# Half-slot w2 weight loads at the start and end of the expert stream, with the ring semaphore counts adjusted

A Trainium2 kernel in raw Bass, reviewed for correctness before it was run.

## The reference

~~~python
import jax, jax.numpy as jnp
from jax import lax
import numpy as np
D_MODEL = 1024
BATCH = 1
SEQ = 256
DEPTH = 1
DEC_BATCH = 8
DEC_SEQ = 1
PAST_LEN = 2048
PAGE_SIZE = 128
D_CONV = D_MODEL // 2
CONV_GROUPS = 4
CONV_WIDTH = 3
D_REC = D_MODEL // 2
N_REC_HEADS = 4
HEAD_K = D_REC // N_REC_HEADS
HEAD_V = D_REC // N_REC_HEADS
D_MIX = D_CONV + D_REC
CHUNK = 64
N_META = 16
N_EXPERTS = 32
TOP_K = 4
D_FF = D_MODEL
SWIGLU_LIMIT = 7.0
SWIGLU_ALPHA = 1.702
EPS = 1e-5
SPLIT_SIZES = (D_CONV, D_CONV, D_CONV, D_REC, D_REC, D_REC, D_REC)
SPLIT_POINTS = tuple(int(p) for p in np.cumsum(SPLIT_SIZES)[:-1])
D_IN = sum(SPLIT_SIZES)
kernel_name = "hymba_conv_hgrn2_moe_step"
def _rmsnorm(x, g):
    xf = x.astype(jnp.float32)
    out = xf * lax.rsqrt(jnp.mean(xf * xf, axis=-1, keepdims=True) + EPS)
    return (out * g.astype(jnp.float32)).astype(x.dtype)
def _gla_chunk(S0, q, k, v, logf):
    b = jnp.cumsum(logf.astype(jnp.float32), axis=2)
    C = q.shape[2]
    causal = jnp.tril(jnp.ones((C, C), dtype=bool))
    diff = b[:, :, :, None, :] - b[:, :, None, :, :]
    decay = jnp.exp(jnp.where(causal[:, :, None], diff, -jnp.inf))
    scores = jnp.einsum('bhtk,bhsk,bhtsk->bhts', q, k, decay)
    o = (jnp.einsum('bhts,bhsv->bhtv', scores, v)
         + jnp.einsum('bhtk,bhkv->bhtv', q * jnp.exp(b), S0))
    b_last = b[:, :, -1:, :]
    S_new = (jnp.exp(b_last[:, :, 0, :])[..., None] * S0
             + jnp.einsum('bhsk,bhsv->bhkv', k * jnp.exp(b_last - b), v))
    return S_new.astype(S0.dtype), o.astype(q.dtype)
def _gla_scan(S0, q, k, v, logf, chunk):
    Bn, H, T, _ = q.shape
    n = T // chunk
    def split(a):
        return jnp.moveaxis(a.reshape(Bn, H, n, chunk, a.shape[-1]), 2, 0)
    def step(S, xs):
        return _gla_chunk(S, *xs)
    S, o = lax.scan(step, S0, (split(q), split(k), split(v), split(logf)))
    return S, jnp.moveaxis(o, 0, 2).reshape(Bn, H, T, -1)
def _token_mixers(u, conv_buf, S0, conv_w, lb, rec_gain, segments):
    Bn, T, _ = u.shape
    bg, cg, hv, q, fx, iv, og = jnp.split(u, SPLIT_POINTS, axis=-1)
    bx = bg * hv
    xp = jnp.concatenate([conv_buf.astype(bx.dtype), bx], axis=1)
    conv = sum(conv_w[j] * xp[:, j:j + T] for j in range(CONV_WIDTH))
    y_conv = cg * conv
    new_buf = xp[:, T:]
    f = lb.astype(u.dtype) + (1 - lb.astype(u.dtype)) * jax.nn.sigmoid(fx)
    logf = jnp.log(f)
    kk = 1 - f
    def heads(a, d):
        return a.reshape(Bn, T, N_REC_HEADS, d).transpose(0, 2, 1, 3)
    qh, kh, vh, lfh = heads(q, HEAD_K), heads(kk, HEAD_K), heads(iv, HEAD_V), heads(logf, HEAD_K)
    S = S0
    outs = []
    start = 0
    for length, chunk in segments:
        sl = slice(start, start + length)
        S, o = _gla_scan(S, qh[:, :, sl], kh[:, :, sl], vh[:, :, sl], lfh[:, :, sl], chunk)
        outs.append(o)
        start += length
    o = jnp.concatenate(outs, axis=2)
    of = o.astype(jnp.float32)
    o = (of * lax.rsqrt(jnp.mean(of * of, axis=-1, keepdims=True) + EPS)).astype(u.dtype)
    o = o.transpose(0, 2, 1, 3).reshape(Bn, T, D_REC)
    y_rec = o * rec_gain * jax.nn.silu(og)
    return jnp.concatenate([y_conv, y_rec], axis=-1), new_buf, S
def _moe(x, router_w, router_b, w1, b1, w2, b2):
    logits = x.astype(jnp.float32) @ router_w.astype(jnp.float32) + router_b.astype(jnp.float32)
    top_logits, top_idx = lax.top_k(logits, TOP_K)
    gates = jax.nn.softmax(top_logits, axis=-1)
    combine = jnp.einsum('tk,tke->te', gates,
                         jax.nn.one_hot(top_idx, N_EXPERTS, dtype=jnp.float32)).astype(x.dtype)
    out = jnp.zeros_like(x)
    for e in range(N_EXPERTS):
        a = x @ w1[e] + b1[e]
        glu = jnp.minimum(a[:, ::2], SWIGLU_LIMIT)
        lin = jnp.clip(a[:, 1::2], -SWIGLU_LIMIT, SWIGLU_LIMIT)
        act = glu * jax.nn.sigmoid(SWIGLU_ALPHA * glu) * (lin + 1)
        out = out + combine[:, e:e + 1] * (act @ w2[e] + b2[e])
    return out
def setup_inputs(seed: int = 0) -> dict:
    key = jax.random.key(seed)
    ks = jax.random.split(key, 20)
    f32 = jnp.float32
    nrm = lambda k, shape, s: jax.random.normal(k, shape, f32) * s
    return {
        "x_prompt": nrm(ks[0], (BATCH, SEQ, D_MODEL), 1.0),
        "x_sample": nrm(ks[1], (DEC_BATCH, DEC_SEQ, D_MODEL), 1.0),
        "state_conv": nrm(ks[2], (DEPTH, DEC_BATCH, CONV_WIDTH - 1, D_CONV), 1.0),
        "state_rec": nrm(ks[3], (DEPTH, DEC_BATCH, N_REC_HEADS, HEAD_K, HEAD_V), 0.5),
        "meta_tokens": nrm(ks[4], (N_META, D_MODEL), 1.0),
        "norm_mix": 1.0 + nrm(ks[5], (DEPTH, D_MODEL), 0.02),
        "w_in": nrm(ks[6], (DEPTH, D_MODEL, D_IN), D_MODEL ** -0.5),
        "conv_w": nrm(ks[7], (DEPTH, CONV_WIDTH, D_CONV), CONV_WIDTH ** -0.5),
        "rec_lower_bound": nrm(ks[8], (DEPTH + 1, D_REC), 0.1),
        "rec_norm": 1.0 + nrm(ks[9], (DEPTH, D_REC), 0.02),
        "w_out": nrm(ks[10], (DEPTH, D_MIX, D_MODEL), D_MIX ** -0.5),
        "norm_ffn": 1.0 + nrm(ks[11], (DEPTH, D_MODEL), 0.02),
        "router_w": nrm(ks[12], (DEPTH, D_MODEL, N_EXPERTS), D_MODEL ** -0.5),
        "router_b": nrm(ks[13], (DEPTH, N_EXPERTS), 0.01),
        "expert_w1": nrm(ks[14], (DEPTH, N_EXPERTS, D_MODEL, 2 * D_FF), D_MODEL ** -0.5),
        "expert_b1": nrm(ks[15], (DEPTH, N_EXPERTS, 2 * D_FF), 0.01),
        "expert_w2": nrm(ks[16], (DEPTH, N_EXPERTS, D_FF, D_MODEL), D_FF ** -0.5),
        "expert_b2": nrm(ks[17], (DEPTH, N_EXPERTS, D_MODEL), 0.01),
        "norm_final": 1.0 + nrm(ks[18], (D_MODEL,), 0.02),
    }
def reference(x_prompt, x_sample, state_conv, state_rec, meta_tokens, norm_mix, w_in,
              conv_w, rec_lower_bound, rec_norm, w_out, norm_ffn, router_w, router_b,
              expert_w1, expert_b1, expert_w2, expert_b2, norm_final):
    Bp = x_prompt.shape[0]
    meta = jnp.broadcast_to(meta_tokens.astype(x_prompt.dtype), (Bp, N_META, D_MODEL))
    h_p = jnp.concatenate([meta, x_prompt], axis=1)
    h_s = x_sample
    lb_all = jnp.cumsum(jax.nn.softmax(rec_lower_bound.astype(jnp.float32), axis=0), axis=0)
    conv_p_l, rec_p_l, conv_s_l, rec_s_l = [], [], [], []
    for l in range(DEPTH):
        Lp = h_p.shape[1]
        Bs, Ls = h_s.shape[0], h_s.shape[1]
        n_p = Bp * Lp
        tok = jnp.concatenate([h_p.reshape(-1, D_MODEL), h_s.reshape(-1, D_MODEL)], axis=0)
        u = _rmsnorm(tok, norm_mix[l]) @ w_in[l]
        u_p = u[:n_p].reshape(Bp, Lp, D_IN)
        u_s = u[n_p:].reshape(Bs, Ls, D_IN)
        zero_buf = jnp.zeros((Bp, CONV_WIDTH - 1, D_CONV), u.dtype)
        zero_S = jnp.zeros((Bp, N_REC_HEADS, HEAD_K, HEAD_V), u.dtype)
        y_p, cb_p, S_p = _token_mixers(u_p, zero_buf, zero_S, conv_w[l], lb_all[l], rec_norm[l],
                                       ((N_META, N_META), (Lp - N_META, CHUNK)))
        y_s, cb_s, S_s = _token_mixers(u_s, state_conv[l], state_rec[l], conv_w[l], lb_all[l],
                                       rec_norm[l], ((Ls, Ls),))
        conv_p_l.append(cb_p)
        rec_p_l.append(S_p)
        conv_s_l.append(cb_s)
        rec_s_l.append(S_s)
        mix = jnp.concatenate([y_p.reshape(-1, D_MIX), y_s.reshape(-1, D_MIX)], axis=0) @ w_out[l]
        h_p = h_p + mix[:n_p].reshape(Bp, Lp, D_MODEL)
        h_s = h_s + mix[n_p:].reshape(Bs, Ls, D_MODEL)
        if l == DEPTH - 1:
            h_p = h_p[:, N_META:]
        n_p = h_p.shape[0] * h_p.shape[1]
        tok = jnp.concatenate([h_p.reshape(-1, D_MODEL), h_s.reshape(-1, D_MODEL)], axis=0)
        ff = _moe(_rmsnorm(tok, norm_ffn[l]), router_w[l], router_b[l],
                  expert_w1[l], expert_b1[l], expert_w2[l], expert_b2[l])
        h_p = h_p + ff[:n_p].reshape(h_p.shape)
        h_s = h_s + ff[n_p:].reshape(h_s.shape)
    y_prompt = _rmsnorm(h_p, norm_final)
    y_sample = _rmsnorm(h_s, norm_final)
    new_conv_prompt = jnp.stack(conv_p_l, axis=0)
    new_rec_prompt = jnp.stack(rec_p_l, axis=0)
    new_conv_sample = jnp.stack(conv_s_l, axis=0)
    new_rec_sample = jnp.stack(rec_s_l, axis=0)
    return (y_prompt, y_sample, new_conv_prompt, new_rec_prompt, new_conv_sample, new_rec_sample)
_drawn_inputs = setup_inputs
def setup_inputs(seed=0):
    import zlib
    import numpy as np
    out = dict(_drawn_inputs(seed))
    spreads = {}
    factors = {'rec_norm': 2.934,
     'expert_b1': 8.0,
     'expert_b2': 8.0,
     'norm_final': 8.447,
     'router_b': 3.802}
    for name, (base, spread) in spreads.items():
        noise = np.random.default_rng([zlib.crc32(name.encode()), seed]).standard_normal(out[name].shape)
        drawn = base * np.exp(spread * noise) if base else spread * noise
        out[name] = __import__('jax').numpy.asarray(drawn.astype(out[name].dtype))
    for name, factor in factors.items():
        out[name] = (out[name] * factor).astype(out[name].dtype)
    return out
~~~

## The kernel before

This version passed the check below.

Parts that the change does not touch are left out, as marked.

~~~python
import concourse.bass as bass
from concourse import mybir
from contextlib import ExitStack
F32 = mybir.dt.float32
BF16 = mybir.dt.bfloat16
U32 = mybir.dt.uint32
I32 = mybir.dt.int32
ALU = mybir.AluOpType
ACT = mybir.ActivationFunctionType
AX = mybir.AxisListType
P = 128
D = 1024
KT = D // P
HALF = D // 2
NS, NM, NP = 8, 16, 256
S0C, P0C = 0, NS + NM
TOK = NS + NM + NP
NT = NP + NS
HEADS = 4
E = 32
TOPK = 4
CAP = 64
PASSES = -(-NT // CAP)
PAIRS = E // 2
SLOTS = 8
LOADS = 12
LEVELS = 7
EPS = 1e-5
LIMIT = 7.0
ALPHA = 1.702
BG, CG, HV, QG, FX, IV, OG = range(7)
ORDER = [2, 0, 1]
TILE_COL = [P0C, P0C + P, 0]
TILE_ROWS = [P, P, NS + NM]
WIDE = [4 * P, 4 * P, P]
def bcast(ap, shape):
    return ap.to_broadcast(shape)
def build_step(nc, x_prompt, x_sample, state_conv, state_rec, meta_tokens, norm_mix, w_in, conv_w,
# ... lines 39 to 42 left out
    with ctx:
        def sem(name):
            return ctx.enter_context(nc.semaphore(name))
        ring = ctx.enter_context(nc.sbuf_tensor("ring", [P, SLOTS, 4096], F32))
        ARENA = 23450
        mem = ctx.enter_context(nc.sbuf_tensor("mem", [P, ARENA], F32))
# ... lines 49 to 108 left out
        hssq_left, hbias = small[:, 126:127], small[:, 127:128]
        hi = ring[:, 6, :]
        lo = ring[:, 4, :]
        x3 = cut(hi[:, 0:3072], D)
        xn3 = cut(lo[:, 0:3072], D)
# ... lines 114 to 119 left out
        N_ALL = 8 * P + HEADS * NM
# ... lines 121 to 139 left out
        H_AT = [0, P + NS, P]
# ... lines 141 to 164 left out
            return ap.rearrange("p (a j) -> p a j", a=2)
        def part_cols(t):
            at = (t % 2) * HALF + (t // 2) * P
            return slice(at, at + P)
        hn_hi_mid_lo = [halves_of(from_(qC, 1536)), halves_of(from_(yT, 1536)), halves_of(from_(b1_raw, 1536))]
        oh5 = from_(bx, 2 * 192, 1024).bitcast(BF16).rearrange("p (k i e s) -> p k i e s", k=2, i=3, e=2)
        ohg5 = from_(b1_raw, 2 * 384, 1536).rearrange("p (k i e s) -> p k i e s", k=2, i=3, e=2)
        ohgT = route[:, 1464:1464 + NT]
        late = from_(lb2, HALF, 512)
        xgT4 = from_(xT, 2 * D).rearrange("p (k t s) -> p k t s", k=2, t=KT)
        glu, sig, lin = [from_(vtok, D, D * n) for n in range(3)]
        actT3 = cut(sig, P)
        ysb = from_(qhat, D)
        sel4 = from_(qS, 128)[0:96, :].bitcast(BF16).rearrange("p (k e s) -> p k e s", k=2, e=2)
        gfin = from_(bx, D)
        fin3 = cut(from_(glu, 3 * D), D)
        late0 = from_(xT, HALF)[0:NS, :]
        ps = ctx.enter_context(nc.psum_tensor("ps", [P, 8, 512], F32))
        psA = ps[:, 0:4, :].rearrange("p a n -> p (a n)")
        psY = ps[:, 4:6, :].rearrange("p a n -> p (a n)")
        x_in = [sem(f"x_in{i}") for i in range(3)]
        gain_in, crow_in, s0_in, const_in, xres_in, gffn_in, b2_in, gfin_in = [
            sem(n) for n in ("gain_in", "crow_in", "s0_in", "const_in", "xres_in",
                             "gffn_in", "b2_in", "gfin_in")]
        win_in = [sem(f"win_in{g}") for g in range(7)]
        wout_in = [sem(f"wout_in{g}") for g in range(2)]
        ring_in = [sem(f"ring_in{t}") for t in range(SLOTS)]
        b1_in = sem("b1_in")
        out_done, state_out, rec_out, conv_out = [
            sem(n) for n in ("out_done", "state_out", "rec_out", "conv_out")]
        pool_const, pool_link, dve_link = [sem(n) for n in ("pool_const", "pool_link", "dve_link")]
        ident_sb, own_sb, fS_sb, s0f_sb, mixc_ps = [
            sem(n) for n in ("ident_sb", "own_sb", "fS_sb", "s0f_sb", "mixc_ps")]
        gains_ps, gains_sb, x_sq, rstd_x, xn_sb, xT_ps, xT_act, xT_dve = [
            sem(n) for n in ("gains_ps", "gains_sb", "x_sq", "rstd_x", "xn_sb", "xT_ps", "xT_act", "xT_dve")]
        lb_sub, lb_exp = [sem(n) for n in ("lb_sub", "lb_exp")]
        fx_ps, fx_exp, f_sb, logf_sb, kk_sb, iv_ps, v_sb, q_ps, q_sb, og_ps, og_exp, sog_sb = [
            sem(n) for n in ("fx_ps", "fx_exp", "f_sb", "logf_sb", "kk_sb", "iv_ps", "v_sb", "q_ps", "q_sb",
                             "og_ps", "og_exp", "sog_sb")]
        sums_sb, diff_sb, exp_sb, wl_sb, score_ps, score_sb, decay_sb, decay_exp, khat_sb, khatT_ps, khatT_sb, qhat_sb = [
            sem(n) for n in ("sums_sb", "diff_sb", "exp_sb", "wl_sb", "score_ps", "score_sb", "decay_sb", "decay_exp",
                             "khat_sb", "khatT_ps", "khatT_sb", "qhat_sb")]
        bg_ps, bg_sb, hv_ps, bx_sb, cg_ps, conv_sb, yconv_sb, nconv_sb, ncrow_ps = [
            sem(n) for n in ("bg_ps", "bg_sb", "hv_ps", "bx_sb", "cg_ps", "conv_sb", "yconv_sb", "nconv_sb",
                             "ncrow_ps")]
        state_ps, state_sb, o_ps, osq_sb, oss_sb, yrec_sb, yT_ps, yTrec_sb, hs_sb = [
            sem(n) for n in ("state_ps", "state_sb", "o_ps", "osq_sb", "oss_sb", "yrec_sb", "yT_ps",
                             "yTrec_sb", "hs_sb")]
        vdiag_sb, outer_ps, snew_sb, os_ps, os_sb = [
            sem(n) for n in ("vdiag_sb", "outer_ps", "snew_sb", "os_ps", "os_sb")]
        mix_ps, h_sb, h_sq, hrstd_act, hrec_sb, hT_ps, hT_act, hT_dve, logitT_ps = [
            sem(n) for n in ("mix_ps", "h_sb", "h_sq", "hrstd_act", "hrec_sb", "hT_ps", "hT_act", "hT_dve",
                             "logitT_ps")]
        hi_sb, mid_sb, rest_sb, lo_sb, pool_parts, router_sc = [
            sem(n) for n in ("hi_sb", "mid_sb", "rest_sb", "lo_sb", "pool_parts", "router_sc")]
        logit_ps, gate_sub, gate_exp, member_sb, pos_ps, count_ps, combT_ps, combT_sb = [
            sem(n) for n in ("logit_ps", "gate_sub", "gate_exp", "member_sb", "pos_ps",
                             "count_ps", "combT_ps", "combT_sb")]
        comb_sb, max_sb, oh0_sb, xgT0_dve = [sem(n) for n in ("comb_sb", "max_sb", "oh0_sb", "xgT0_dve")]
        pos_moved, oh_sb, ohg_sb, xgT_ps, xgT_sb, ohgT_ps, ohgT_sb, b1_sb = [
            sem(n) for n in ("pos_moved", "oh_sb", "ohg_sb", "xgT_ps", "xgT_sb", "ohgT_ps", "ohgT_sb",
                             "b1_sb")]
        a_ps, w_used, glu_sb, sig_sb, lin_sb, gl_sb, act_sb, actT_ps, actT_sb, y_sb = [
            sem(n) for n in ("a_ps", "w_used", "glu_sb", "sig_sb", "lin_sb", "gl_sb", "act_sb",
                             "actT_ps", "actT_sb", "y_sb")]
        rows_ps, added, late_sb, fin_sb, route_const = [
            sem(n) for n in ("rows_ps", "added", "late_sb", "fin_sb", "route_const")]
        b_ps, end_ps, end_added, fsq_sb, fbias_sb, frt_sb, stored = [
            sem(n) for n in ("b_ps", "end_ps", "end_added", "fsq_sb", "fbias_sb", "frt_sb", "stored")]
        STEPS = [(c, l) for c in range(2) for l in range(LEVELS)]
        SCORES = []
        for s, (c, l) in enumerate(STEPS):
            SCORES += ([("diag", c)] if l == 0 else []) + [("level", s)]
        ROUNDS = [[(0, 0), (1, 0), (2, 0)], [(3, 0), (0, 1), (1, 1)], [(2, 1), (3, 1)]]
        OUTER_BANKS = [0, 1, 4]
        PIECES = [("khat", 0)] + [("score", s) for s in range(3)] + [("outer", 0)] + [("score", s) for s in range(3, 6)]
        PIECES += [("outer", 1), ("score", 6), ("score", 7), ("outer", 2), ("score", 8), ("state", 0)]
        PIECES += [("score", 9), ("recur", 0)] + [("score", s) for s in range(10, 16)] + [("os", 0), ("recur", 1)]
        PROJ = [(g, j) for j in range(4) for g in (BG, HV)] + [(CG, j) for j in range(4)]
        SCHEDULE = []
# ... lines 245 to 250 left out
        def slots(a):
            return ring[:, a, :]
        w_sb = {g: cut(slots(a), 512) for g, a in {FX: 3, IV: 7, QG: 5, OG: 0, BG: 1, HV: 2, CG: 3}.items()}
        wout_sb = [cut(slots(5), D), cut(slots(7), D)]
        w1_v = expert_w1[0].rearrange("e (u p a) n -> e u p a n", a=2, p=P)
        w2_v = expert_w2[0].rearrange("e (u p a) n -> e u p a n", a=4, p=P)
        block = ctx.enter_context(nc.Block())
        def run_passes(eng, first, later, again=None):
            asked = []
            def ask():
                eng.wait_ge(max_sb, 1)
                asked.append(eng.value_load(maxcount_i[0:1, 0:1], min_val=0, max_val=NT))
            first(0, ask)
            most, = asked
            with eng.If(most > CAP):
                if again is not None:
                    again()
                with eng.Fori(1, PASSES) as c:
                    with eng.If(most > c * CAP):
                        later(c)
        def each_pair(eng, c, body, start=0, ask=None):
            with eng.Fori(start, PAIRS // 2 - 1) as i:
                for k in range(2):
                    body(c, i, k, False)
            if ask is not None:
                ask()
            body(c, PAIRS // 2 - 1, 0, False)
            body(c, PAIRS // 2 - 1, 1, True)
        END = [(0, 0), (1, 0), (2, 0), (2, 1), (0, 1), (1, 1)]
        def num(c, i, k):
            return c * PAIRS + i * 2 + k
        def set_no(c, i, k):
            return c * (PAIRS - 1) + i * 2 + k
        def landed(eng, c, i, k, j):
            pos = LOADS * k + j
            slot = pos % SLOTS
            eng.wait_ge(ring_in[slot], (c * (PAIRS // 2) + i) * 48 + 16 * (pos // SLOTS) + 16)
            return slot
        @block.sync
        def _(sp):
            for i in range(2):
                sp.dma_start(x3[:, i, :], x_prompt[0, i * P:(i + 1) * P, :]).then_inc(x_in[i], 16)
            sp.dma_start(x3[0:NS, 2, :], x_sample[:, 0, :]).then_inc(x_in[2], 16)
            sp.dma_start(x3[NS:NS + NM, 2, :], meta_tokens).then_inc(x_in[2], 16)
            sp.dma_start(w_sb[FX], w_group(FX)).then_inc(win_in[FX], 16)
            sp.dma_start(w_sb[IV], w_group(IV)).then_inc(win_in[IV], 16)
            sp.dma_start(w_sb[QG], w_group(QG)).then_inc(win_in[QG], 16)
            sp.dma_start(w_sb[OG], w_group(OG)).then_inc(win_in[OG], 16)
            sp.dma_start(w_sb[BG], w_group(BG)).then_inc(win_in[BG], 16)
            sp.dma_start(w_sb[HV], w_group(HV)).then_inc(win_in[HV], 16)
            sp.wait_ge(xT_ps, KT)
            for h in range(HEADS):
                sp.dma_start(s0[:, h], state_rec[0, :, h].rearrange("b k v -> k b v")).then_inc(s0_in, 16)
            sp.wait_ge(fx_ps, HEADS)
            sp.dma_start(w_sb[CG], w_group(CG)).then_inc(win_in[CG], 16)
            wout_v = w_out[0].rearrange("(t p) n -> p t n", p=P)
            sp.wait_ge(q_ps, HEADS)
            sp.dma_start(wout_sb[0], wout_v[:, 0:4, :]).then_inc(wout_in[0], 16)
            sp.wait_ge(iv_ps, 3)
            sp.dma_start(wout_sb[1], wout_v[:, 4:8, :]).then_inc(wout_in[1], 16)
            def load(k, j, e):
                slot = (LOADS * k + j) % SLOTS
                if j < 8:
                    sp.dma_start(cut(ring[:, slot, :], 2 * D), w1_v[e, j // 2]).then_inc(ring_in[slot], 16)
                else:
                    sp.dma_start(cut(ring[:, slot, :], D), w2_v[e, (j - 8) // 2]).then_inc(ring_in[slot], 16)
            sp.wait_ge(og_ps, 3)
            for j in range(1):
                load(0, j, j % 2)
            sp.wait_ge(hv_ps, 4)
            for j in range(1, 3):
                load(0, j, j % 2)
            sp.wait_ge(cg_ps, 4)
            for j in range(3, 4):
                load(0, j, j % 2)
            sp.wait_ge(snew_sb, 2 * HEADS)
            for h in range(HEADS):
                sp.dma_start(new_rec_sample[0, :, h].rearrange("b k v -> k b v"), s0[:, h]).then_inc(state_out, 16)
            sp.wait_ge(state_sb, 3)
            sp.dma_start(new_rec_prompt[0, 0].rearrange("h k v -> k h v"),
                         srec3[:, 0].rearrange("p (h v) -> p h v", h=HEADS)).then_inc(rec_out, 16)
            sp.wait_ge(os_ps, HEADS)
            sp.wait_ge(state_out, 16 * HEADS)
            for j in range(4, 5):
                load(0, j, j % 2)
            sp.wait_ge(mixc_ps, 3)
            for j in range(5, 6):
                load(0, j, j % 2)
            sp.wait_ge(yrec_sb, 3)
            for j in range(6, 7):
                load(0, j, j % 2)
            sp.wait_ge(mix_ps, 5)
            for j in range(7, 8):
                load(0, j, j % 2)
            for j in range(8, LOADS):
                sp.wait_ge(w_used, j - SLOTS + 1)
                load(0, j, j % 2)
            def load_pair(c, i, k, last):
                n = num(c, i, k)
                for j in range(LOADS):
                    sp.wait_ge(w_used, n * LOADS + j - SLOTS + 1)
                    load(k, j, i * 4 + 2 * k + j % 2)
            def store_rows(c):
                for n, (i, half) in enumerate(((0, 0), (0, 1), (1, 0), (1, 1))):
                    at = slice(half * HALF, (half + 1) * HALF)
                    sp.wait_ge(fin_sb, c * 5 + n + 1)
                    sp.dma_start(y_prompt[0, i * P:(i + 1) * P, at], fin3[:, i, at]).then_inc(out_done, 16)
                sp.wait_ge(fin_sb, c * 5 + 5)
                sp.dma_start(y_sample[:, 0, :], fin3[0:NS, 2]).then_inc(out_done, 16)
            def first_pass(c, ask):
                load_pair(c, 0, 1, False)
                each_pair(sp, c, load_pair, start=1, ask=ask)
                store_rows(c)
            def again():
                sp.wait_ge(out_done, 80)
                sp.sem_inc(stored, 1)
            def later_pass(c):
                each_pair(sp, c, load_pair)
                store_rows(c)
                sp.wait_ge(out_done, c * 80 + 80)
                sp.sem_inc(stored, 1)
            run_passes(sp, first_pass, later_pass, again)
            sp.wait_ge(rec_out, 16)
            sp.wait_ge(conv_out, 32)
            sp.wait_ge(out_done, 80)
        @block.gpsimd
        def _(pool):
            linked = [0]
            def link(ins):
                linked[0] += 1
# ... lines 381 to 416 left out
            for h in range(HEADS):
                pool.tensor_tensor(s0[:, h], s0[:, h], bcast(fS3[:, h].unsqueeze(2), [P, NS, P]), ALU.mult)\
                    .then_inc(s0f_sb, 1)
            for part in range(3):
                pool.dma_start(b1_raw[32 * part:32 * part + 32, :], expert_b1[0]).then_inc(b1_in, 16)
            pool.wait_ge(b1_in, 48)
            link(pool.tensor_copy(b1_parts[0:96, :], b1_raw[0:96, :]))
            link(pool.tensor_tensor(b1_raw[0:96, :], b1_raw[0:96, :], b1_parts[0:96, :], ALU.subtract))
# ... lines 425 to 444 left out
            pool.iota(iota32, pattern=[[1, E]], base=0, channel_multiplier=0,
                      allow_small_or_imprecise_dtypes=True)
            pool.iota(iota64, pattern=[[1, CAP]], base=1, channel_multiplier=0,
                      allow_small_or_imprecise_dtypes=True)
            pool.memset(ones_b, 1.0)
# ... lines 450 to 457 left out
            pool.wait_ge(b1_sb, 1)
            hi_s, mid_s, lo_s = [hn_hi_mid_lo[2][0:NS, part, :] for part in range(3)]
            pool.wait_ge(hrec_sb, 1)
            link(pool.tensor_scalar(in_unit(rest3[0:NS, 2]), by_unit(h3[0:NS, 2]), hrstd[0:NS, 2:3], None, ALU.mult))
# ... lines 462 to 468 left out
        def _(act):
# ... lines 470 to 477 left out
            for i in range(3):
                r = TILE_ROWS[i]
                act.wait_ge(x_in[i], 32 if i == 2 else 16)
                last = act.activation(xn3[0:r, i], x3[0:r, i], ACT.Square, accum_out=ssq[0:r, i:i + 1])
                last.then_inc(x_sq, 1)
# ... lines 483 to 506 left out
            def exps(n):
                c, l = STEPS[n]
                act.wait_ge(diff_sb, n + 1)
                for half in range(2):
                    part = ex3[:, n % 2].rearrange("p (m a i) -> p m a i", a=2, i=1 << l)[:, :, half]
                    last = act.activation(part, part, ACT.Exp, scale=(-1.0, 1.0)[half])
                last.then_inc(exp_sb, 1)
# ... lines 514 to 612 left out
            def pair(c, i, k, last):
# ... lines 614 to 627 left out
                if last:
                    act.wait_ge(added, set_no(c, i, k) * 3 + 3)
                    act.activation(late0, late[CAP:CAP + NS, :], ACT.Copy).then_inc(late_sb, 1)
                    act.activation(small[:, 110:111], small[:, 111:112], ACT.Sqrt)
                for half in range(2):
                    at = slice(half * HALF, (half + 1) * HALF)
                    if half == 0:
                        act.wait_ge(b_ps, n + 1)
                    else:
                        act.wait_ge(w_used, n * LOADS + LOADS)
                    act.activation(ysb[:, at], psY[:, at], ACT.Copy).then_inc(y_sb, 1)
            def finish(c):
# ... lines 640 to 673 left out
        def _(dve):
# ... lines 675 to 872 left out
            def add_mix(i, half):
                at = slice(half * HALF, (half + 1) * HALF)
                dve.wait_ge(mix_ps, 2 + 2 * i + half)
                dve.tensor_tensor(h3[:, i, at], h3[:, i, at], ps[:, (6, 4)[i] + half, :], ALU.add).then_inc(h_sb, 1)
            def members(i, logit, first=False):
                r = [P, P, NS][i]
                dve.wait_ge(logit_ps, logit)
# ... lines 880 to 950 left out
            def of_pair(ap3, p):
                return bcast(ap3[:, :, bass.ds(p * 2, 2)].unsqueeze(3), [P, 3, 2, CAP])
            def one_hots(n, k, p, first=False):
                choose(k, p)
                dve.tensor_tensor(oh5[:, k], of_pair(posm3, p),
# ... lines 956 to 969 left out
            def finish(c):
# ... lines 971 to 990 left out
                for n0, (n, i) in enumerate(((2, 0), (3, 1), (1, 2))):
# ... lines 992 to 1000 left out
                    else:
                        dve.scalar_tensor_tensor(fin3[0:r, i], h3[0:r, i], frstd[0:r, i:i + 1], gfin[0:r],
                                                 ALU.mult, ALU.mult).then_inc(fin_sb, 1)
            def pair(c, i, k, last, adds=True, first=False):
                n = num(c, i, k)
                if not last:
# ... lines 1007 to 1013 left out
                for half in range(2):
# ... lines 1015 to 1017 left out
                    else:
                        dve.wait_ge(w_used, n * LOADS + 8)
                    dve.tensor_scalar(glu[:, at], psA[:, half * D:(half + 1) * D:2], LIMIT, None, ALU.min)\
                        .then_inc(glu_sb, 1)
# ... lines 1022 to 1064 left out
            def later_pass(c):
                dve.wait_ge(stored, c)
                dve.memset(late[CAP:CAP + NS, :], 0.0)
                dve.wait_ge(ohgT_ps, c * PAIRS)
                dve.tensor_scalar(posm3, posm3, -float(CAP), None, ALU.add).then_inc(pos_moved, 1)
                dve.wait_ge(pos_moved, c)
                one_hots(c * PAIRS, 0, 0)
# ... lines 1072 to 1077 left out
        def _(pe):
# ... lines 1079 to 1087 left out
            for i in range(3):
# ... lines 1089 to 1091 left out
                for t in range(KT):
                    r, at = TILE_ROWS[i], TILE_COL[i]
                    last = pe.transpose(ps[:, t, at:at + r], xn3[0:r, i, t * P:(t + 1) * P], ident[0:r, 0:r])
                    if i == 2:
                        last.then_inc(xT_ps, 1)
            def rows_of(g, i, bank, done):
                at = TILE_COL[i]
                for t in range(KT):
                    last = mm(ps[:, bank, :], xT3[:, t, at:at + P], w_sb[g][:, t, :],
                              start=(t == 0), stop=(t == KT - 1))
                last.then_inc(done, 1)
            def stacked(g, bank, done):
                for t in range(KT):
                    for h in range(HEADS):
                        last = mm(ps[32 * h:32 * h + 32, bank, 0:P], xT3[:, t, 0:32],
                                  w_sb[g][:, t, h * P:(h + 1) * P], start=(t == 0), stop=(t == KT - 1))
                last.then_inc(done, 1)
            def columns_of(g, j, bank, done, first=False):
                pe.wait_ge(win_in[g], 16)
                for t in range(KT):
                    if first:
                        pe.wait_ge((xT_act, xT_dve)[t % 2], max(t // 2 + 1, 2 - t % 2))
                    last = mm(ps[:, bank, 0:TOK], w_sb[g][:, t, j * P:(j + 1) * P], xT3[:, t, :],
                              start=(t == 0), stop=(t == KT - 1))
                last.then_inc(done, 1)
            for h in range(HEADS):
                if h >= 2:
# ... lines 1119 to 1213 left out
            last.then_inc(ncrow_ps, 1)
            def mix(i, first, halves=(0, 1), steps=range(4)):
                for n in halves:
                    for t in steps:
# ... lines 1218 to 1220 left out
                return last
            def mix_samples(first):
                for t in range(4):
                    for n in range(2):
                        k = t if first else 4 + t
                        at = 64 * (t % 2) + 32 * n
                        last = mm(ps[at:at + NS, 2, :], yT3[:, k, 0:NS],
                                  wout_sb[k // 4][:, t, n * 512:(n + 1) * 512], start=(k < 2), stop=(k >= KT - 2))
                return last
# ... lines 1230 to 1245 left out
            pe.wait_ge(yTrec_sb, 3)
            mix_samples(False).then_inc(mix_ps, 1)
            for n in range(2):
                mix(0, False, [n]).then_inc(mix_ps, 1)
            def turn_rows(i, bank, columns):
                r = [P, P, NS][i]
# ... lines 1252 to 1255 left out
                last.then_inc(hT_ps, 1)
            def route(at, width, steps, done=None):
                for t in steps:
                    g = t % 4
                    last = mm(ps[32 * g:32 * g + 32, 2, at:at + width], router3[:, t], hT3[:, t, at:at + width],
                              start=(t < 4), stop=(t >= 4))
                if done is not None:
                    last.then_inc(done, 1)
            def logits(i):
                r = [P, P, NS][i]
                return mm(ps[0:r, 3, 96 + i * E:96 + (i + 1) * E], logitT[:, H_AT[i]:H_AT[i] + r], stack,
                          start=True, stop=True)
            POS_ORDER = [2, 0, 1]
            def positions(i):
                before = POS_ORDER[:POS_ORDER.index(i) + 1]
                for m in before:
                    last = mm(ps[:, 3, 192 + i * E:192 + (i + 1) * E], upto_b if m == i else ones_b, member_b3[:, m],
                              start=(m == before[0]), stop=(m == i))
                return last
            pe.wait_ge(h_sb, 1)
            turn_rows(2, 3, range(KT))
            mix(1, False, [0]).then_inc(mix_ps, 1)
            pe.wait_ge(h_sb, 3)
            turn_rows(0, 0, range(KT))
            mix(1, False, [1], range(2))
            pe.wait_ge(router_sc, 1)
            pe.wait_ge(hT_act, 2)
            pe.wait_ge(hT_dve, 1)
            route(0, P + NS, range(KT), logitT_ps)
            mix(1, False, [1], range(2, 3))
            pe.wait_ge(route_const, 1)
            pe.wait_ge(hT_act, 3)
            logits(0)
            logits(2).then_inc(logit_ps, 1)
            mix(1, False, [1], range(3, 4)).then_inc(mix_ps, 1)
            pe.wait_ge(h_sb, 4)
            turn_rows(1, 6, range(4))
# ... lines 1293 to 1302 left out
            logits(1).then_inc(logit_ps, 1)
            def gather_first(m, part, steps=range(KT)):
                for t in steps:
                    last = mm(ps[:, 6 + t // 4, (t % 4) * P:(t % 4 + 1) * P], hn_hi_mid_lo[m][:, part, part_cols(t)],
                              oh5[:, 0, m].rearrange("p e s -> p (e s)"), start=(m == 2 and part == 0 and t % 4 == 0),
                              stop=(m == 1 and part == 2 and t % 4 == 3))
                    if m == 1 and part == 2 and t % 4 == 3:
                        last.then_inc(xgT_ps, 1)
            pe.wait_ge(b1_sb, 1)
            pe.wait_ge(oh0_sb, 1)
            pe.wait_ge(pool_parts, 2)
            for part in range(3):
                gather_first(2, part)
            pe.wait_ge(member_sb, 3)
            positions(1).then_inc(pos_ps, 1)
            for n, m in enumerate(POS_ORDER):
                last = mm(ps[:, 4, 0:E], ones_b, member_b3[:, m], start=(n == 0), stop=(n == 2))
            last.then_inc(count_ps, 1)
            pe.wait_ge(mid_sb, 2)
            for part in range(2):
                gather_first(0, part)
            pe.wait_ge(oh0_sb, 2)
            for part, done in enumerate((hi_sb, mid_sb, lo_sb)):
                if part == 2:
                    pe.wait_ge(lo_sb, 1)
                    gather_first(0, part)
                for half in range(2):
                    pe.wait_ge(done, (3, 3, 2)[part] + half)
                    gather_first(1, part, range(half, KT, 2))
            def gather(n, k):
                pe.wait_ge(oh_sb, n + 1)
                for t in range(KT):
                    out = ps[:, 6 + t // 4, (t % 4) * P:(t % 4 + 1) * P]
                    for m in range(3):
                        for part in range(3):
                            last = mm(out, hn_hi_mid_lo[m][:, part, part_cols(t)],
                                      oh5[:, k, m].rearrange("p e s -> p (e s)"),
                                      start=(m == 0 and part == 0), stop=(m == 2 and part == 2))
                    if t % 4 == 3:
                        last.then_inc(xgT_ps, 1)
            def bias(k):
                for b in range(4):
                    mm(ps[:, b, :], sel4[:, k].rearrange("p e s -> p (e s)"),
                       b1_parts[0:96, b * 512:(b + 1) * 512], start=True, stop=False)
            def rows(m, left, right):
                r = [P, P, NS][m]
                for half in range(2):
                    to = ps[:, 4 + 2 * m + half, :] if m < 2 else ps[CAP * half:CAP * half + NS, 4, :]
                    last = mm(to, left[:, m * P:m * P + r], right[:, half * HALF:(half + 1) * HALF],
                              start=True, stop=True)
                last.then_inc(rows_ps, 1)
            def end_rows(c):
                for n, (m, half) in enumerate(END):
                    r = [P, P, NS][m]
                    if n == 0:
                        pe.wait_ge(y_sb, (c + 1) * (2 * PAIRS) - 1)
                    if n == 3:
                        pe.wait_ge(y_sb, (c + 1) * (2 * PAIRS))
                    mm(ps[0:r, (0, 2, 6)[m] + half, :], ohgT[:, m * P:m * P + r], ysb[:, half * HALF:(half + 1) * HALF],
                       start=True, stop=True).then_inc(end_ps, 1)
            def turn_comb():
                pe.wait_ge(comb_sb, 1)
                for i in range(3):
                    r = [P, P, NS][i]
                    last = pe.transpose(ps[0:E, 5, i * P:i * P + r], comb3[0:r, i], ident[0:r, 0:r])
                last.then_inc(combT_ps, 1)
                pe.wait_ge(max_sb, 1)
            def pair(c, i, k, last, adds="y", first=False):
                n = num(c, i, k)
                nth = set_no(c, i, k)
                if adds == "y":
                    pe.wait_ge(lin_sb, n * 2)
                if adds == "none":
                    pe.wait_ge(end_added, c * 7)
                bias(k)
                pe.wait_ge(xgT_sb, n * 2 + 2)
                if first:
                    pe.wait_ge(xgT0_dve, 1)
                for t in range(KT):
                    if t % 2 == 0:
                        slot = [landed(pe, c, i, k, t + e) for e in range(2)]
                    for b in range(4):
                        for e in range(2):
                            col = (t % 2) * 2 * D + b * HALF
                            done = mm(ps[CAP * e:CAP * e + CAP, b, :], xgT4[:, k, t, CAP * e:CAP * e + CAP],
                                      ring[:, slot[e], col:col + HALF], start=False, stop=(t == KT - 1))
                            if t % 2 and b == 3:
                                done.then_inc(w_used, 1)
                        if t == KT - 1 and b == 1:
                            done.then_inc(a_ps, 1)
                    if adds == "b2" and t == 0:
                        turn_comb()
                    if adds != "none" and t in (1, 2, 4):
                        m = (1, 2, 4).index(t)
                        if adds == "y" and m == 0:
                            pe.wait_ge(y_sb, n * 2)
                        if adds == "b2" and m == 0:
                            pe.wait_ge(b2_in, 16)
                            pe.wait_ge(combT_sb, 1)
                        if m == 2:
                            pe.wait_ge(added, nth * 3 + 1)
                        rows(m, *((ohgT, ysb) if adds == "y" else (combT, b2_sb)))
                if adds != "none":
                    pe.wait_ge(added, nth * 3 + 3)
                if not last:
                    gather(n + 1, 1 - k)
                pe.wait_ge(ohg_sb, n + 1)
                for m in range(3):
                    r = [P, P, NS][m]
                    done = pe.transpose(ps[:, 4, m * P:m * P + r], ohg5[0:r, k, m].rearrange("p e s -> p (e s)"),
                                        ident[0:r, 0:r])
                done.then_inc(ohgT_ps, 1)
                if not last:
                    pe.wait_ge(xgT_sb, n * 2 + 4)
                for half in range(2):
                    pe.wait_ge(act_sb, n * 2 + half + 1)
                    for q in range(4):
                        done = pe.transpose(ps[:, 6 + half, q * P:(q + 1) * P],
                                            lin[:, half * HALF + q:(half + 1) * HALF:4], ident)
                    done.then_inc(actT_ps, 1)
                pe.wait_ge(ohgT_sb, n + 1)
                for v in range(2):
                    pe.wait_ge(actT_sb, n * 2 + v + 1)
                    slot = [landed(pe, c, i, k, 8 + 2 * v + e) for e in range(2)]
                    for half in range(2):
                        for t in range(4):
                            for e in range(2):
                                col = t * D + half * HALF
                                done = mm(ps[CAP * e:CAP * e + CAP, 4 + half, :],
                                          actT3[:, 4 * v + t, CAP * e:CAP * e + CAP],
                                          ring[:, slot[e], col:col + HALF], start=(v == 0 and t == 0),
                                          stop=(v == 1 and t == 3))
                                if half and t == 3:
                                    done.then_inc(w_used, 1)
                        if v and half == 0:
                            done.then_inc(b_ps, 1)
            def first_pass(c, ask):
                pe.wait_ge(oh_sb, 1)
                pair(c, 0, 0, False, adds="b2", first=True)
                pair(c, 0, 1, False)
                each_pair(pe, c, pair, start=1, ask=ask)
                end_rows(c)
            def later_pass(c):
                gather(c * PAIRS, 0)
                pair(c, 0, 0, False, adds="none")
                pair(c, 0, 1, False)
                each_pair(pe, c, pair, start=1)
                end_rows(c)
            run_passes(pe, first_pass, later_pass)
INPUTS = ["x_prompt", "x_sample", "state_conv", "state_rec", "meta_tokens", "norm_mix", "w_in", "conv_w",
          "rec_lower_bound", "rec_norm", "w_out", "norm_ffn", "router_w", "router_b", "expert_w1", "expert_b1",
          "expert_w2", "expert_b2", "norm_final"]
OUTPUT_SHAPES = [(1, NP, D), (NS, 1, D), (1, 1, 2, HALF), (1, 1, HEADS, P, P), (1, NS, 2, HALF),
                 (1, NS, HEADS, P, P)]
def kernel(**inputs):
    import numpy as np
    import concourse.bacc as bacc
    from concourse.bass_utils import run_bass_kernel_spmd
    nc = bacc.Bacc("TRN2", target_bir_lowering=False, num_devices=1, dynamic_dma_scratch_size=4096)
    arrays, args = {}, []
    for name in INPUTS:
        a = np.ascontiguousarray(inputs[name])
        arrays[f"in_{name}"] = a
        args.append(nc.dram_tensor(f"in_{name}", a.shape, mybir.dt.from_np(a.dtype), kind="ExternalInput").ap())
    for i, shape in enumerate(OUTPUT_SHAPES):
        args.append(nc.dram_tensor(f"out_{i}", shape, F32, kind="ExternalOutput").ap())
# ... lines 1469 to 1472 left out
~~~

## The change

The expert weights stream through an eight-slot ring, and each w2 load normally waits for a whole slot to be free and is consumed only as a whole. The change cuts the first pair's loads 8 and 9 into two half-slot DMAs, so the first half can start as soon as the t=0 matmuls have released the lower half of slots 0 and 1 (new semaphore `w_half`). It also cuts the last pair's loads 10 and 11 into halves, so the final matmuls can begin on contraction steps 0 and 1 while steps 2 and 3 are still arriving. `landed` gains terms that account for the additional increments on the affected slots.

~~~diff
--- before.py
+++ after.py
@@ -188,9 +188,9 @@
                              "gffn_in", "b2_in", "gfin_in")]
         win_in = [sem(f"win_in{g}") for g in range(7)]
         wout_in = [sem(f"wout_in{g}") for g in range(2)]
         ring_in = [sem(f"ring_in{t}") for t in range(SLOTS)]
-        b1_in = sem("b1_in")
+        b1_in, w_half = sem("b1_in"), sem("w_half")
         out_done, state_out, rec_out, conv_out = [
             sem(n) for n in ("out_done", "state_out", "rec_out", "conv_out")]
         pool_const, pool_link, dve_link = [sem(n) for n in ("pool_const", "pool_link", "dve_link")]
         ident_sb, own_sb, fS_sb, s0f_sb, mixc_ps = [
@@ -280,12 +280,17 @@
         def num(c, i, k):
             return c * PAIRS + i * 2 + k
         def set_no(c, i, k):
             return c * (PAIRS - 1) + i * 2 + k
-        def landed(eng, c, i, k, j):
+        SPLIT_FIRST = [8 % SLOTS, 9 % SLOTS]
+        SPLIT_LAST = [(2 * LOADS - 2) % SLOTS, (2 * LOADS - 1) % SLOTS]
+        def landed(eng, c, i, k, j, first=False, extra=0):
             pos = LOADS * k + j
             slot = pos % SLOTS
-            eng.wait_ge(ring_in[slot], (c * (PAIRS // 2) + i) * 48 + 16 * (pos // SLOTS) + 16)
+            split_before = 16 if slot in SPLIT_FIRST and not first else 0
+            split_each = 16 if slot in SPLIT_LAST else 0
+            eng.wait_ge(ring_in[slot], c * (PAIRS // 2 * 48 + split_each) + i * 48 + 16 * (pos // SLOTS) + 16
+                        + split_before + extra)
             return slot
         @block.sync
         def _(sp):
             for i in range(2):
@@ -341,16 +346,32 @@
                 load(0, j, j % 2)
             sp.wait_ge(mix_ps, 5)
             for j in range(7, 8):
                 load(0, j, j % 2)
-            for j in range(8, LOADS):
+            def load_half(k, j, e, half):
+                slot = (LOADS * k + j) % SLOTS
+                sp.dma_start(cut(ring[:, slot, 2048 * half:2048 * half + 2048], D),
+                             w2_v[e, (j - 8) // 2, :, 2 * half:2 * half + 2]).then_inc(ring_in[slot], 16)
+            for j in (8, 9):
+                sp.wait_ge(w_half, j - 7)
+                load_half(0, j, j % 2, 0)
+            for j in (8, 9):
+                sp.wait_ge(w_used, j - 7)
+                load_half(0, j, j % 2, 1)
+            for j in range(10, LOADS):
                 sp.wait_ge(w_used, j - SLOTS + 1)
                 load(0, j, j % 2)
             def load_pair(c, i, k, last):
                 n = num(c, i, k)
-                for j in range(LOADS):
+                for j in range(LOADS - 2 if last else LOADS):
                     sp.wait_ge(w_used, n * LOADS + j - SLOTS + 1)
                     load(k, j, i * 4 + 2 * k + j % 2)
+                if last:
+                    for half in range(2):
+                        for j in range(LOADS - 2, LOADS):
+                            if half == 0:
+                                sp.wait_ge(w_used, n * LOADS + j - SLOTS + 1)
+                            load_half(k, j, i * 4 + 2 * k + j % 2, half)
             def store_rows(c):
                 for n, (i, half) in enumerate(((0, 0), (0, 1), (1, 0), (1, 1))):
                     at = slice(half * HALF, (half + 1) * HALF)
                     sp.wait_ge(fin_sb, c * 5 + n + 1)
@@ -1379,16 +1400,18 @@
                 if first:
                     pe.wait_ge(xgT0_dve, 1)
                 for t in range(KT):
                     if t % 2 == 0:
-                        slot = [landed(pe, c, i, k, t + e) for e in range(2)]
+                        slot = [landed(pe, c, i, k, t + e, first) for e in range(2)]
                     for b in range(4):
                         for e in range(2):
                             col = (t % 2) * 2 * D + b * HALF
                             done = mm(ps[CAP * e:CAP * e + CAP, b, :], xgT4[:, k, t, CAP * e:CAP * e + CAP],
                                       ring[:, slot[e], col:col + HALF], start=False, stop=(t == KT - 1))
                             if t % 2 and b == 3:
                                 done.then_inc(w_used, 1)
+                            if first and t == 0 and b == 3:
+                                done.then_inc(w_half, 1)
                         if t == KT - 1 and b == 1:
                             done.then_inc(a_ps, 1)
                     if adds == "b2" and t == 0:
                         turn_comb()
@@ -1422,21 +1445,26 @@
                     done.then_inc(actT_ps, 1)
                 pe.wait_ge(ohgT_sb, n + 1)
                 for v in range(2):
                     pe.wait_ge(actT_sb, n * 2 + v + 1)
+                    split = last and v
                     slot = [landed(pe, c, i, k, 8 + 2 * v + e) for e in range(2)]
-                    for half in range(2):
-                        for t in range(4):
-                            for e in range(2):
-                                col = t * D + half * HALF
-                                done = mm(ps[CAP * e:CAP * e + CAP, 4 + half, :],
-                                          actT3[:, 4 * v + t, CAP * e:CAP * e + CAP],
-                                          ring[:, slot[e], col:col + HALF], start=(v == 0 and t == 0),
-                                          stop=(v == 1 and t == 3))
-                                if half and t == 3:
-                                    done.then_inc(w_used, 1)
-                        if v and half == 0:
-                            done.then_inc(b_ps, 1)
+                    for part in range(2 if split else 1):
+                        if part:
+                            slot = [landed(pe, c, i, k, 8 + 2 * v + e, extra=16) for e in range(2)]
+                        steps = range(2 * part, 2 * part + 2) if split else range(4)
+                        for half in range(2):
+                            for t in steps:
+                                for e in range(2):
+                                    col = t * D + half * HALF
+                                    done = mm(ps[CAP * e:CAP * e + CAP, 4 + half, :],
+                                              actT3[:, 4 * v + t, CAP * e:CAP * e + CAP],
+                                              ring[:, slot[e], col:col + HALF], start=(v == 0 and t == 0),
+                                              stop=(v == 1 and t == 3))
+                                    if half and t == 3:
+                                        done.then_inc(w_used, 1)
+                            if v and half == 0 and steps[-1] == 3:
+                                done.then_inc(b_ps, 1)
             def first_pass(c, ask):
                 pe.wait_ge(oh_sb, 1)
                 pair(c, 0, 0, False, adds="b2", first=True)
                 pair(c, 0, 1, False)
~~~

## The check

The check is the build for the chip, then a run in the instruction-level simulator with its race detector on. The run must end, and the outputs must be finite and agree with the reference within bounds. The ways it can end:

A. it passes
B. a data race: two accesses to the same memory (SBUF, PSUM or DRAM) that nothing orders, a PSUM bank conflict among them
C. a semaphore race: a wait that different increments can meet, or an increment or clear that is not ordered with a wait and can change what the wait sees
D. deadlock or hang: instructions wait on each other for ever, whether the build finds the cycle, the simulator stops, or the run times out
E. NaN or inf turns up in an output or on the way
F. wrong values: finite, but they differ from the reference by more than the check allows
G. a read of memory that was never written or still holds another tile's data, or an access out of bounds
H. the build refuses the kernel: no space, an operand or instruction that the hardware rules do not allow, or a check of the builder such as low-precision accumulation
I. the chip stops the program with an error

## The review, before the run

**Last-pair split, `ring_in[6]` and `ring_in[7]`: least trusted.** With `last`, SP issues half 0 of j=10, half 0 of j=11, half 1 of j=10, half 1 of j=11. `sp.wait_ge(w_used, ...)` runs only under `if half == 0`, so nothing waits for half 0 to land before half 1 starts. Both halves of one slot use `.then_inc(ring_in[slot], 16)` on the same semaphore.

Count slot 6 with c=0, i=7, k=1:
- Seven full trips give 7*48 = 336.
- Positions 6 and 14 bring it to 368.
- Half 0 brings it to 384 and half 1 to 400.

PE's first wait, `landed(pe, c, i, k, 8 + 2 * v + e)`, is for 7*48 + 32 + 16 = 384. The second, with `extra=16`, is for 400.

The 400 is sound because it needs everything. The 384 is not. From 368, with 32 increments outstanding from two unordered DMAs, 384 can be reached by any mix of sixteen, for example eight from each half. PE would then read columns 0:2048 before half 0 is complete.

The Trainium skill's page "DMA: Bandwidth & Descriptors" describes exactly this: two DMAs in flight on one semaphore let the later one's engine completions fill the earlier one's count. It says the same queue does not make completion FIFO. Both halves are 128-partition transfers that spread over sixteen engines, so partial counts are real.

The old ring never had this. A slot was reloaded only after `w_used`, which follows the matmuls that waited for the slot's previous load. The other shared DMA semaphores whose waits are visible (`x_in[2]`, `b1_in`, `state_out`, `conv_out`, `out_done`) are waited on only for a complete batch. A race detector that tracks which increments can satisfy a wait should object to 384.

**First-pair split, slots 0 and 1: safe.** The initial load gives 16 and the halves give 32 and 48. With `first`, the t=0 wait is 16. The v=0 wait is 16+16+16 = 48, so both halves are required and no wait stands at 32. Half 0 is issued after PE has passed 16, through `w_half`.

**Overwriting the ring in the first pair: safe.** At t=0, PE reads columns 0:2048 of slots 0 and 1. `w_half` fires on b==3 for each e, the last such reader. Half 1 overwrites 2048:4096 only after `w_used` 1 and 2, which fire at t=1, b==3. PE completes in order.

**Overwriting the ring in the last pair: safe.** Positions 22 and 23 reuse slots 6 and 7 from positions 14 and 15 (j=2, 3). The waits n*12+3 and n*12+4 are those loads' releases. They free the whole slot, so half 1 needs no further release.

**Later counts: consistent.** Slot 0 at k=1, j=4 waits 64 and has received 64. At i=1, pos 0 it waits 80. Slots 6 and 7 receive 400 per pass, matching `c * (PAIRS // 2 * 48 + split_each)`. The one-time extra on slots 0 and 1 is `split_before`, which is not multiplied by c.

**Other semaphores: consistent.** `w_used` still gets eight plus four per pair, since t==3 with half==1 occurs only in part 1. `b_ps` fires once, because `steps[-1] == 3` excludes part 0. No wait cycle appears: loads 0 to 7 are all issued before SP waits on `w_half`.

**Shapes: match.** `cut(ring[:, slot, 2048*half:...], D)` and the `w2_v` slice are both [128, 2, 1024]. Steps 2*half and 2*half+1 fall on the columns PE reads. Part 0 reads are disjoint from half 1's destination.

**PSUM: safe.** Banks 4 and 5 still start at v=0, t=0 and stop at v=1, t=3. The order changes but no second start intervenes. ACT reads bank 4 only after part 1 finishes half 0.

**Build limits: safe.** One more semaphore makes about 156 named ones, under the 256 on the core, of which some are reserved. The split loads have constant expert indices.

Chances: A 13%, B 7%, C 74%, D 2%, E 0.5%, F 1%, G 1%, H 1%, I 0.5%.

Forecast: C.

## The result

The version failed with a semaphore race.

~~~text
SemaphoreRace: PE (I-4723) waits for semaphore $126 ring_in6 >= 384, which can be met by SP (I-398) (incremented it to 384) and also by SP (I-401) (incremented it to 400): on hardware the wait may pass after either.
~~~

## Why

The fault is in the last pair's split loads on SP. The lines are:

`for half in range(2):`
`for j in range(LOADS - 2, LOADS):`
`if half == 0:`
`sp.wait_ge(w_used, n * LOADS + j - SLOTS + 1)`
`load_half(k, j, i * 4 + 2 * k + j % 2, half)`

Both halves of a slot increment one semaphore, through `.then_inc(ring_in[slot], 16)`. The only wait in the loop is on `w_used`, and only for half 0. It says that PE has released the slot. Nothing makes SP wait for half 0 to land before it issues half 1, so both DMAs of a slot can be in flight together.

The numbers in the message follow for slot 6 in the first pass (c=0). Each step of `i` puts positions 6, 14 and 22 on this slot, which is 48 counts. Seven steps give 336. In the last step, i=7, positions 6 and 14 bring it to 368. Position 22 is j=10 of k=1, now split: half 0 takes it to 384 and half 1 to 400. The two SP instructions named in the message are therefore those two halves, I-398 and I-401.

On PE, the part 0 wait is the call `landed(pe, c, i, k, 8 + 2 * v + e)` with v=1 and e=0. It gives 0 + 7\*48 + 16\*2 + 16 = 384, with no `split_before` for slot 6. The part 1 wait adds `extra=16` and asks for 400.

A wait for 400 needs all 32 counts of the two halves. A wait for 384 needs sixteen of them, whichever half they come from, so half 1 can supply some. That is what the tool states: the wait "can be met by SP (I-398) (incremented it to 384) and also by SP (I-401) (incremented it to 400)".

Slot 7 has the same pattern with j=11. By the same count its first wait is also 384 and its second 400. The tool named only slot 6.

The split at the start of the stream differs. Slots 0 and 1 go from 16 to 32 and 48, and PE's next wait on them is 48. No wait stands at 32, so no wait lies between the two halves' increments. The `w_half` semaphore, the `steps` ranges, and the `w_used` and `b_ps` counts have no part in this failure.

No repair is shown. One that keeps the overlap is a separate semaphore for the second half of each split slot in the last pair (not run):

- Reuse `wout_in[0]` and `wout_in[1]`, which stand at 16 and are not used again, as `tail_in[0]` and `tail_in[1]`. Half 1 of j=10 and j=11 increments `tail_in[j - 10]` by 16.
- In part 1, PE waits for `tail_in[e] >= 16 * (c + 2)` in place of the `extra=16` wait.
- Drop `split_each` from `landed`, since slots 6 and 7 again receive 48 per step and 384 per pass.

Then only half 0 can take `ring_in[6]` from 368 to 384, and only half 1 can raise the tail semaphore to the value that PE waits for. That would cure the ordering and not just quiet the check. Making SP wait for half 0 before issuing half 1 would also order the two, at the cost of the overlap between the two DMAs of a slot (not run).

The evidence does not settle whether other faults lie behind this one. The run shows one report and no comparison of the outputs, and the start split is judged here only by counting.

## On a chip

It can do harm on a chip: the Trainium skill's page "DMA: Bandwidth & Descriptors" says that engines finish a DMA independently, and that two DMAs in flight on one semaphore let the later one's completions fill the earlier one's count, with stale reads observed on trn2. By the code, PE would then multiply by w1 data left in part of slot 6 or 7, giving wrong values with no error; this kernel was not shown running on a chip.

## The review in hindsight

The review named the failing wait before the run, down to slot, trip and value. The deciding step was to ask what could lift the semaphore to the value of the first wait, where checking that the totals came out even would not have been enough. It wrote that "384 can be reached by any mix of sixteen, for example eight from each half".

It also saw why the old ring was free of this: a slot was reloaded only after `w_used`, so one load was in flight per semaphore. The same test cleared the start split, where "no wait stands at 32".

It listed the data race at a lower chance and put the semaphore race first, which matches the tool. No flaw that changes the verdict shows in the steps that the run bears on; "any mix" is too wide, since an engine's increment for half 1 lands after its earlier write for half 0, so half 1 can supply at most eight of the sixteen.

## What to carry to other kernels

When one DMA is split in two so that a consumer can start on the first part, look for a wait whose value lies between the two increments. If both DMAs can be in flight on one semaphore, that value does not say which one landed; the full total, with no further DMA in flight on that semaphore, says that both did. Give each in-flight part its own semaphore, or wait for the first before issuing the second. Counts that balance at the end of each pass do not show that an intermediate wait is sound.
